# A change to a kernel

A Trainium2 kernel in raw Bass. Each change is traced through the code before it is run; then its result is given, and at the end why.

## The inputs

From the reference program:

~~~python
D_MODEL = 1024
BATCH = 1
SEQ = 256
DEPTH = 1
N_META = 16
ATTN_HEADS = 4
ATTN_HEAD_DIM = 64
ATTN_VALUE_DIM = 2 * ATTN_HEAD_DIM
ATTN_WIDTH = ATTN_HEADS * ATTN_VALUE_DIM
CONV_WIDTH = D_MODEL - ATTN_WIDTH
CONV_K = 3
MIX_WIDTH = ATTN_WIDTH + CONV_WIDTH
IN_PROJ_WIDTH = 3 * ATTN_WIDTH + 3 * CONV_WIDTH
N_EXPERTS = 16
EC_CAPACITY_FACTOR = 2
D_FF_EXPERT = 2 * D_MODEL
ROPE_THETA = 10000.0
Q_BLOCK = 128
NORM_EPS = 1e-6
N_BRANCHES = 4
BRANCH_WIDTH = 512
D_FF = 4 * D_MODEL
DN_HEADS = 4
DN_HEAD_DIM = 128
DN_CONV = 4
DN_CHUNK = 64
MLA_HEADS = 4
MLA_Q_RANK = 256
MLA_KV_RANK = 128
MLA_NOPE = 128
MLA_ROPE = 64
MLA_V = 128
MLA_QK_DIM = MLA_NOPE + MLA_ROPE
SG_GROUPS = 4
SG_GROUP_DIM = 128
SG_CHUNK = 128
FOX_HEADS = 4
FOX_HEAD_DIM = 128
D_IN = sum(IN_SPLITS)
_drawn_inputs = setup_inputs
def setup_inputs(seed=0):
    out = dict(first_inputs(seed))
    for name, value in second_inputs(seed + 1).items():
        if name != "x":
            out[name + "_2"] = value
    return out
def setup_inputs(seed=0):
    import zlib
    import numpy as np
    out = dict(_drawn_inputs(seed))
    spreads = {}
    factors = {'lambda_q1': 8.0,
     'attn_subln_g': 3.729,
     'ffn_norm_g': 3.964,
     'mla_q_norm_g_2': 6.351,
     'mla_kv_norm_g_2': 3.432,
     'mla_qk_q_g_2': 6.075,
     'mla_qk_k_g_2': 6.016,
     'fox_q_norm_g_2': 4.181,
     'fox_k_norm_g_2': 4.613,
     'dn_out_norm_g_2': 3.466,
     'sg_v_norm_g_2': 4.938,
     'sg_b_s_2': 3.411}
    for name, (base, spread) in spreads.items():
        noise = np.random.default_rng([zlib.crc32(name.encode()), seed]).standard_normal(out[name].shape)
        drawn = base * np.exp(spread * noise) if base else spread * noise
        out[name] = __import__('jax').numpy.asarray(drawn.astype(out[name].dtype))
    for name, factor in factors.items():
        out[name] = (out[name] * factor).astype(out[name].dtype)
    return out
~~~

## The kernel

This version passes the check below. Parts that the changes do not touch are left out, as marked.

~~~python
from contextlib import ExitStack
from itertools import cycle
import numpy as np
import concourse.bass as bass
from concourse import mybir
F32 = mybir.dt.float32
F32R = mybir.dt.float32r
I32 = mybir.dt.int32
ALU = mybir.AluOpType
ACT = mybir.ActivationFunctionType
AX = mybir.AxisListType.X
P = 128
D = 1024
# ... lines 14 to 17 left out
EPS = 1e-6
# ... lines 19 to 31 left out
V_N2 = 405
# ... lines 33 to 39 left out
WR = 4
# ... lines 41 to 85 left out
    def mark(self, name, *event, by=1):
        self.count[name] = self.count.get(name, 0) + by
        if not self.final:
            assert event not in self.value, event
        self.value[event] = (name, self.count[name])
        return self.sem(name), by
    def at(self, *event):
        if not self.final:
            return None, 0
        name, n = self.value[event]
        return self.sem(name), n
    def now(self, name):
        return self.sem(name), self.count.get(name, 0)
# ... lines 99 to 101 left out
    def wait_ge(self, sem, value):
        if sem is not None and self.reached.get(sem.name, 0) < value:
            self.e.wait_ge(sem, value)
            self.reached[sem.name] = value
class Rehearsal:
    def then_inc(self, sem, by):
        return self
# ... lines 109 to 113 left out
    def wait_ge(self, sem, value):
        return self
# ... lines 116 to 121 left out
        before, self.held[bank] = self.held.get(bank), tile
        self.where[tile] = bank
        return before
    def of(self, *tile):
        return self.where.get(tile, 0)
# ... lines 127 to 131 left out
class Memory:
    def __init__(self, nc):
        base = -(-nc.sbuf_base // 64) * 64
        nc_top = 57048
        def sb(name, col, cols, dt=F32):
            return nc.alloc_sbuf_tensor_at("sb_" + name, [P, cols], dt, offset=base + 4 * col)[:, :]
        self.cst = cst = sb("cst", 0, NCST)
        self.vec = vec = sb("vec", 992, 416)
        self.gbc = sb("gbc", 1408, 1024)
        hx = 2432
        self.H = sb("H", hx, 3072).rearrange("p (t d) -> p t d", t=3)
# ... lines 143 to 148 left out
        self.ident = cst[:, C_ID:C_ID + 128]
# ... lines 150 to 162 left out
        self.ss, self.rs, self.mhalf = small(4), small(4), small(16)
# ... lines 164 to 169 left out
        self.fr = small(16)
# ... lines 171 to 181 left out
        at = [ring0]
# ... lines 183 to 190 left out
        at[0] = ring0 + 2048 * (WH_SLOT + 2)
# ... lines 192 to 203 left out
        at[0] = mix0
        self.qraw, self.t1, self.t2 = take("qraw", 2 * L, 2), take("t1", 2 * L, 2), take("t2", 2 * L, 2)
        at[0] = ar0
# ... lines 207 to 218 left out
        at[0] = ar0
        self.XG = take("XG", 8 * 576, 8)
        self.S = sb("S", at[0], 2 * NE * CAP, F32R).rearrange("p (a b c) -> p a b c", a=2, b=NE)
        at[0] += 2 * NE * CAP
        self.GA, self.GT = take("GA", 256, 2), take("GT", 256, 2)
        at[0] = ar0 + 6272
# ... lines 225 to 230 left out
        hi = sb("XNhi", xn0, 2048, F32R).rearrange("p (t c) -> p t c", t=2)
        lo = [sb("XNlo0", xn0 + 2048, 1024, F32R), sb("XNlo1", hx + 2048, 1024, F32R)]
        self.XNp = [[hi[:, ti, :] for ti in range(2)], lo]
        at[0] = ring0
        hr = sb("hr", at[0], 4096, F32R).rearrange("p (q c) -> p q c", q=2)
        self.hT = [hr[:, q, :].rearrange("p (k c) -> p k c", k=8) for q in range(2)]
# ... lines 237 to 244 left out
        self.raw = [sb(f"raw{r}", raw0 + 1024 * r, 1024) for r in range(RAW)]
        at[0] = raw0 + 1024 * RAW
        KW = take("KW", NK2 + NW2)
        self.KW, self.KT, self.VW = KW, KW[:, 0:NK2], KW[:, NK2:NK2 + NW2]
        at[0] = ring0 + 2048 * WP_SLOT
        wp = sb("wp", at[0], WR * 2048, F32R).rearrange("p (w q c) -> p w q c", w=WR, q=2)
        self.wp_hi, self.wp_lo = [wp[:, w, 0, :] for w in range(WR)], [wp[:, w, 1, :] for w in range(WR)]
        big0 = at[0] = at[0] + WR * 2048
# ... lines 253 to 261 left out
        self.PT = sb("PT", hx + 2048, 512).rearrange("p (t c) -> p t c", t=2)
        self.CT1 = sb("CT1", hx + 2560, 512).rearrange("p (t c) -> p t c", t=2)
# ... lines 264 to 300 left out
        self.MB = self.KT[:, K_MB:K_MB + 256]
        self.R0 = R4[:, 0:256]
        self.SCs = [KDT[:, 256 * j:256 * j + 256] for j in range(4)]
        self.PTs = [self.SC[:, 0, :], self.SC[:, 1, :], self.PT[:, 0, :], self.PT[:, 1, :]]
        self.MT = NN[:, 0:2048].rearrange("p (m c) -> p m c", m=8)
        self.TM = self.SC
        at[0] = big0
# ... lines 308 to 318 stand in the diff
        c = slice(128 * (j % 2), 128 * (j % 2) + 128)
        w, hi, lo = (v.rearrange("p (k c) -> p k c", k=8) for v in (self.ring[i], self.wh[j % 5], self.ring_lo[i]))
        return w[:, :, c], hi, lo[:, :, c]
    def BT(self, i):
        return self.BTf[:, 1024 * BPOS[i]:1024 * BPOS[i] + 1024].rearrange("p (h c) -> p h c", h=4)
    def gate_room(self, i, m):
        at = (0, 2048, 2048, 0)[i] + m * 256
# ... lines 326 to 338 left out
def pe_program(pe, m, sig, banks):
    e, at, mark = pe.e, sig.at, sig.mark
    PS, ident = m.PS, m.ident
    def room(bank, *tile):
        before = banks.put(bank, *tile)
        if before is not None:
            pe.wait_ge(*at("out", *before))
        return bank
    pe.wait_ge(*at("ident"))
    for ti, (c0, n) in enumerate(TT):
        for half in range(2):
            b = room(2 * ti + half, "hnT1", ti, half)
            pe.wait_ge(*at("xn1", ti))
            for k in range(4):
                c = half * 4 + k
                ins = e.transpose(PS[:, b, k * 128:k * 128 + n], m.XN[0:n, ti, c * 128:c * 128 + 128], ident[0:n, 0:n])
# ... lines 355 to 361 left out
        hi = m.first_piece(j)[1]
# ... lines 363 to 365 left out
        hi, lo = first(j)
        for k in range(8):
            e.matmul(PS[:, b, 0:L], lo[:, k, :], m.hnp[0][:, k, :], start=False, stop=False)
        for ti in range(3):
# ... lines 370 to 379 left out
    for ti in range(3):
# ... lines 381 to 386 left out
    for ti, (c0, n) in enumerate(TT):
# ... lines 388 to 403 left out
        ti, h = divmod(u, 4)
# ... lines 405 to 413 left out
        ti, h = divmod(u, 4)
# ... lines 415 to 421 left out
        ti, h = divmod(u, 4)
# ... lines 423 to 431 left out
    def turn_out(ti):
        c0, n = TT[ti]
        b = room(5 if ti < 2 else 4, "oT", ti)
        pe.wait_ge(*at("o normed", ti))
# ... lines 436 to 451 left out
    def out_tile(ti, db, bank):
# ... lines 453 to 462 left out
        ins.then_inc(*mark("pe_out", "in", "wo", ti, db))
# ... lines 464 to 478 left out
    for c in range(4):
        for g in range(4):
            ch, db = 4 * (g % 2) + c, g // 2
# ... lines 482 to 503 left out
    for ti, (c0, n) in enumerate(TT):
        pe.wait_ge(*at("aff", ti))
        ins = e.transpose(PS[0:16, b, c0:c0 + n], m.af[0:n, ti, :], ident[0:n, 0:n])
# ... lines 507 to 509 left out
    for ti, (c0, n) in enumerate(TT[:2]):
        ins = e.transpose(PS[0:n, b, ti * 16:ti * 16 + 16], m.aT[0:16, c0:c0 + n], ident[0:16, 0:16])
# ... lines 512 to 543 left out
    def gates(p):
        b = room(next(misc), "gt", p)
        for ti in range(2):
            pe.wait_ge(*at("gated", p, ti))
            ins = e.transpose(PS[:, b, ti * 128:ti * 128 + 128], m.GA[:, ti, :], ident)
        ins.then_inc(*mark("pe_moe", "in", "gt", p))
    def scatter(p):
        pe.wait_ge(*at("out", "gt", p))
        pe.wait_ge(*at("out", "y", 2 * p + 1))
        for ti in range(2):
            for db in range(2):
                b = room(next(misc), "sc", p, ti, db)
                e.matmul(PS[:, b, :], m.GT[:, ti, :], m.Y[:, db * 512:db * 512 + 512], start=True, stop=True).then_inc(*mark("pe_moe", "in", "sc", p, ti, db))
    def turn_hidden(ex):
        for q in range(2):
            b = room(next(misc), "ht", ex, q)
            pe.wait_ge(*at("out", "gu", ex, q, 1))
            for i in range(4):
                ins = e.transpose(PS[:, b, i * 128:i * 128 + 128], m.SL[:, q, i * 128:i * 128 + 128], ident)
# ... lines 563 to 588 left out
    def turn_two(src, name):
        for ti in range(2):
            for half in range(2):
                b = room(next(rot), name, ti, half)
                pe.wait_ge(*at(name, ti))
                for k in range(4):
                    c = half * 4 + k
                    ins = e.transpose(PS[:, b, k * 128:k * 128 + 128], src[:, ti, c * 128:c * 128 + 128], ident)
                ins.then_inc(*mark("pe_norm", "in", name, ti, half))
    def normed(name):
        for ti in range(2):
            for half in range(2):
                pe.wait_ge(*at(name + " hi", ti, half))
                pe.wait_ge(*at(name + " lo", ti, half))
# ... lines 603 to 610 left out
        return ins
    def tile_hT(n, *tile):
        v = [x.rearrange("p (k c) -> p k c", k=8) for x in piece(n)]
        b = room(next(rot), *tile)
        return tile3(b, 8, lambda q, k: v[q][:, k, :], lambda q, k: m.hT[q][:, k, :])
    def tile_sides(n, *tile):
# ... lines 617 to 622 stand in the diff
            if k == 0:
                e.matmul(PS[:, b, 0:256], lo[:, 0, :], m.hT[0][:, 0, :], start=False, stop=False)
        return ins
    turn_two(m.XB, "h1")
    normed("h1")
    for i in range(12):
        tile_hT(P_QKV + i, "qkv", i).then_inc(*mark("pe_c_proj", "in", "qkv", i))
    def nat(s):
        g, s4 = divmod(s, 4)
        w = piece(P_NAT + s)
        for k2 in range(2):
            k = 2 * s4 + k2
            for ti in range(2):
                b = room(6 + ti, "nat", g, ti) if k == 0 else 6 + ti
                for q, (p1, p2) in enumerate(PASSES):
                    ins = e.matmul(PS[:, b, :], m.hT[p1][:, k, ti * 128:ti * 128 + 128], w[p2][:, k2 * 512:k2 * 512 + 512],
# ... lines 639 to 644 left out
    def turn4(srcs, after, *tile, rows=128):
        b = room(next(rot), *tile)
        for event in after:
            pe.wait_ge(*at(*event))
        for i, s in enumerate(srcs):
            ins = e.transpose(PS[0:rows, b, i * 128:i * 128 + 128], s, ident)
        return ins
    for ti in range(2):
# ... lines 653 to 674 left out
    for ti in range(2):
        for w, (src, name) in enumerate(((m.N[:, ti, 0:4], "qn"), (m.N[:, ti, 4:8], "kn"), (m.KB[:, ti], "kb"), (m.QD[:, ti], "qd"))):
            turned = [("out", "N", t_, q) for t_ in range(2) for q in range(3)]
            turn4([src[:, h, :] for h in range(4)], [(name, ti), *turned], "T4", ti, w).then_inc(*mark("pe_gdn", "in", "T4", ti, w))
        nat(13 + ti)
    for w, name in ((2, "LT"), (0, "QK")):
        for ti in range(2):
# ... lines 682 to 709 left out
    def sg_mix(ti):
        b = room(next(rot), "sgm", ti)
        pe.wait_ge(*at("sg normed", ti))
# ... lines 713 to 718 left out
    def fox_turn(ti, q):
        turn4([m.F[:, q, ti, 128 * h:128 * h + 128] for h in range(4)], [("fox normed", ti, q)], "ft", ti, q).then_inc(*mark("pe_side", "in", "ft", ti, q))
# ... lines 721 to 772 left out
    for ti in range(2):
# ... lines 774 to 776 left out
        ti, r0 = c // 2, 64 * (c % 2)
# ... lines 778 to 809 left out
        for ti in range(2):
# ... lines 811 to 820 left out
        for ti in range(2):
# ... lines 822 to 839 left out
    def score(u):
        fox, h, ti = UNITS[u]
# ... lines 842 to 849 left out
        else:
            for t_ in range(2):
                for name in ("q1", "q2", "k1", "k2"):
# ... lines 853 to 856 left out
    def turn_scores(u):
        ti = UNITS[u][2]
        b = room(next(rot), "pt", u)
        pe.wait_ge(*at("probs", u))
        for kt in range(ti + 1):
            ins = e.transpose(PS[:, b, kt * 128:kt * 128 + 128], m.SCs[u % 4][:, kt * 128:kt * 128 + 128], ident)
        ins.then_inc(*mark("pe_attn2", "in", "pt", u))
    def value(u):
        fox, h, ti = UNITS[u]
# ... lines 866 to 877 left out
    def key_turn(ti):
        turn4([m.MK[:, ti, h, :] for h in range(4)], [("kgain", ti)], "k1", ti).then_inc(*mark("pe_side", "in", "k1", ti))
        turn4([m.MR[:, ti, h, :] for h in range(4)], [("k rotated", ti)], "k2", ti, rows=64).then_inc(*mark("pe_side", "in", "k2", ti))
# ... lines 881 to 899 left out
    for i in range(4):
        B_ = [m.BH[:, q, i % 2, :].rearrange("p (k c) -> p k c", k=4) for q in range(2)]
        pe.wait_ge(*at("branch hi", i))
        pe.wait_ge(*at("branch lo", i))
        for mo in range(8):
            v = [x.rearrange("p (m k c) -> p m k c", m=2, k=4) for x in piece(P_BRANCH + 4 * i + mo // 2)]
# ... lines 906 to 913 stand in the diff
                                   start=(k == 0 and q == 0), stop=(k == last and q == 2))
                if k == last and (ti, db) != (1, 1):
                    ins.then_inc(*mark("pe_merge", "in", name, ti, db))
        return ins
    mt = [m.hT[0], m.hT[1]]
    for c in range(8):
        w = piece(P_OUT + c)
# ... lines 921 to 928 stand in the diff
        w = piece(P_FF2 + i)
        pe.wait_ge(*at("ff hi", i))
        pe.wait_ge(*at("ff lo", i))
        quad(i, 31, m.fh, w, "ff2").then_inc(*mark("pe_merge", "in", "ff2", 1, 1) if i == 31 else mark("pe_ff", "ff2 used", i))
def act_program(act, m, sig, banks, t):
    e, at, mark, now = act.e, sig.at, sig.mark, sig.now
    PS, H = m.PS, m.H
    e.dma_start(H[:, 0, :], t["x"][:, 0, :]).then_inc(*mark("ld_x0", "x", 0, by=16))
    e.dma_start(H[:, 1, :], t["x"][:, 1, :]).then_inc(*mark("ld_x1", "x", 1, by=16))
    e.dma_start(m.cst[:, 0:256], t["cst"][:, 0:256]).then_inc(*mark("ld_ident", "ident", by=16))
    e.dma_start(H[0:NM, 2, :], t["meta"]).then_inc(*mark("ld_x2", "x", 2, by=16))
    e.dma_start(m.vec[:, 0:NVEC], t["vec"]).then_inc(*mark("ld_vec", "vec", by=16))
    e.dma_start(m.cst[:, 256:], t["cst"][:, 256:]).then_inc(*mark("ld_cst", "rotm", by=16))
    e.dma_start(m.gbc, t["gbc"][0]).then_inc(*mark("ld_gbc", "gbc", 0, by=16))
    for ti, (c0, n) in enumerate(TT):
        act.wait_ge(*at("x", ti))
        act.wait_ge(*now("act_norm"))
        e.activation(m.junk[0:n, :], H[0:n, ti, :], ACT.Square, accum_out=m.ss[0:n, ti:ti + 1]).then_inc(*mark("act_norm", "ss1", ti))
    def first_hi(j):
        w, hi, lo = m.first_piece(j)
# ... lines 949 to 966 left out
    for n in range(8):
# ... lines 968 to 972 left out
        e.mul(m.qraw[:, n % 2, :], PS[:, b, 0:L], 1.0 if n < 4 else 0.125).then_inc(*mark("act_proj", "out", "kq", n))
        first_hi(n + 4)
        if n == 3:
# ... lines 976 to 979 left out
            act.wait_ge(*at("lambda sums"))
            e.activation(m.l3, m.l2, ACT.Exp).then_inc(*mark("act_norm", "lambda exps"))
    for ti, (c0, n) in enumerate(TT):
# ... lines 983 to 998 left out
    def exps(u):
        n = TT[u // 4][1]
        o = 8 * (u % 2)
        for i in range(2):
# ... lines 1003 to 1006 left out
            e.activation(m.Pm[0:n, u % 2, i, :], PS[0:n, b, 0:L], ACT.Exp, bias=m.st[0:n, o + i:o + 1 + i], scale=1.0,
                         accum_out=m.st[0:n, o + 4 + i:o + 5 + i]).then_inc(*mark("act_attn", "out", "s", u, i))
# ... lines 1009 to 1028 left out
    def square(ti):
# ... lines 1030 to 1032 left out
        e.activation(m.junk[0:n, :], H[0:n, ti, :], ACT.Square, accum_out=m.ss[0:n, ti:ti + 1]).then_inc(*mark("act_out", "ss2", ti))
# ... lines 1034 to 1062 left out
    for ti in (0, 2, 1):
# ... lines 1064 to 1066 left out
        e.activation(m.lg[0:n, ti, :], PS[0:n, b, 0:16], ACT.Exp, bias=m.rt[0:n, 4 * ti:4 * ti + 1], scale=1.0,
                     accum_out=m.rt[0:n, 4 * ti + 1:4 * ti + 2]).then_inc(*mark("act_out", "out", "lg", ti))
# ... lines 1069 to 1104 left out
    def turned(name, tmps):
        for ti in range(2):
            for half in range(2):
                act.wait_ge(*at("out", name, ti, half))
                tm = tmps[ti][:, half * 512:half * 512 + 512].rearrange("p (k c) -> p k c", k=4)
                e.copy(m.hT[0][:, half * 4:half * 4 + 4, ti * 128:ti * 128 + 128], tm).then_inc(*mark("act_norm2", name + " hi", ti, half))
    for ti in range(2):
        e.activation(m.sq[ti], H[:, ti, :], ACT.Square, accum_out=m.fr[:, ti:ti + 1]).then_inc(*mark("act_norm2", "sx", ti))
        act.wait_ge(*at("hg", ti))
        e.activation(m.sq[2 + ti], m.XB[:, ti, :], ACT.Square, accum_out=m.fr[:, 2 + ti:3 + ti]).then_inc(*mark("act_norm2", "sy", ti))
    act.wait_ge(*at("h1 scale", 1))
    e.activation(m.XB[:, 1, :], m.XB[:, 1, :], ACT.Copy, scale=m.fr[:, 5:6]).then_inc(*mark("act_norm2", "h1", 1))
# ... lines 1117 to 1136 left out
        for ti in range(2):
# ... lines 1138 to 1153 left out
    e.activation(m.spa, m.spa, ACT.Exp, scale=-1.0).then_inc(*mark("act_gdn", "sp exp"))
    act.wait_ge(*at("out", "nat", 0, 1))
    e.activation(m.beta, m.MS[:, :, 452:456], ACT.Exp, scale=-1.0).then_inc(*mark("act_gdn", "beta exp"))
# ... lines 1157 to 1160 left out
    for ti in range(2):
        act.wait_ge(*at("in", "N", ti, 0))
        e.copy(m.N[:, ti, 0:4, :], PS[:, banks.of("N", ti, 0), :].rearrange("p (g c) -> p g c", g=4)).then_inc(*mark("act_gdn", "out", "N", ti, 0))
    for ti in range(2):
        act.wait_ge(*at("in", "N", ti, 2))
        act.wait_ge(*at("beta"))
        for h in range(4):
            event = ("out", "N", ti, 2) if h == 3 else ("v part", ti, h)
            e.mul(m.N[:, ti, 8 + h, :], PS[:, banks.of("N", ti, 2), 128 * h:128 * h + 128], m.beta[:, ti, h:h + 1]).then_inc(*mark("act_gdn", *event))
# ... lines 1170 to 1174 left out
    def sums(parts, c, *event):
        for g, v in enumerate(parts):
            if g % 4 == 0:
                act.wait_ge(*now("act_sums"))
            said = ("sums", *event) if g == len(parts) - 1 else ("sum", g, *event)
            e.activation(m.JK[:, g % 4, 0:v.shape[1]], v, ACT.Square, accum_out=c[:, g:g + 1]).then_inc(*mark("act_sums", *said))
    for ti in range(2):
# ... lines 1182 to 1189 left out
    for ti in range(2):
# ... lines 1191 to 1194 left out
    for ti in range(2):
        for name, dst, c in (("kg", m.KG, m.bg), ("kd", m.KD, m.ed)):
# ... lines 1197 to 1199 left out
            for h in range(4):
                event = (name, ti) if h == 3 else (name + " part", ti, h)
                e.mul(dst[:, ti, h, :], m.N[:, ti, 4 + h, :], c[:, 4 * ti + h:4 * ti + h + 1]).then_inc(*mark("act_gdn", *event))
    nat(15)
    for ti in range(2):
# ... lines 1205 to 1210 left out
    def gate(n):
# ... lines 1212 to 1224 left out
        e.activation(m.gate_room(n // 8, n % 8), PS[:, banks.of("gate", n), 0:256], ACT.Tanh, scale=0.5).then_inc(*mark("act_gate", "out", "gate", n))
# ... lines 1226 to 1290 left out
        for ti in range(2):
# ... lines 1292 to 1298 left out
        for ti in range(2):
# ... lines 1300 to 1308 left out
    def softmax(u):
# ... lines 1310 to 1313 left out
        e.activation(S_, S_, ACT.Exp, bias=m.sr[:, o:o + 1], scale=1.0, accum_out=m.sr[:, o + 1:o + 2]).then_inc(*mark("act_attn2", "score exp", u))
# ... lines 1315 to 1321 left out
        fox, h, ti = UNITS[u]
# ... lines 1323 to 1330 left out
    def key_turn(ti):
# ... lines 1332 to 1334 left out
        act.wait_ge(*at("in", "k2", ti))
        e.copy(m.K2[0:64, :, tsl], PS[0:64, banks.of("k2", ti), :].rearrange("p (g c) -> p g c", g=4)).then_inc(*mark("act_side", "out", "k2", ti))
    for u in range(16):
# ... lines 1338 to 1341 left out
        if u < 4:
# ... lines 1343 to 1345 left out
            if u % 2 == 0:
                sums([m.MQ[:, ti, h, :] for h in range(4)], m.c4["q", ti], "q", ti)
            else:
                sums([m.MK[:, ti, h, :] for h in range(4)], m.c4["k", ti], "k", ti)
# ... lines 1350 to 1374 left out
            hi(P_BRANCH + 4 * i + s + 3)
        if i < 2:
            branch_hi(i + 2)
    act.wait_ge(*at("in", "br", 3, 7))
    for c in range(8):
        act.wait_ge(*at("MT", 3, c))
# ... lines 1381 to 1395 stand in the diff
    for i in range(32):
        hi(P_FF1 + i + 3)
# ... lines 1398 to 1415 stand in the diff
def first_used(j):
    return ("in", "kq", j) if j < 8 else ("in", "conv", j - 8)
def piece_done(n):
    if n < P_NAT:
        return "in", "qkv", n
    if n < P_GATE:
# ... lines 1422 to 1427 left out
    if n < P_FF1:
        c = n - P_OUT
        return ("in", "h2o", 1, 1) if c == 7 else ("out used", c)
    if n < P_FF2:
        return "in", "ff1", n - P_FF1
    return "ff2 used", n - P_FF2
def dve_program(dve, m, sig, banks, t):
    e, at, mark, now = dve.e, sig.at, sig.mark, sig.now
    PS, H = m.PS, m.H
    mhalf, kk, rr, ang = m.mhalf, m.kk, m.rr, m.ang
    e.memset(mhalf, -0.5).then_inc(*mark("dve_norm", "mhalf"))
    for ti, (c0, n) in enumerate(TT):
        rs = m.rs[0:n, ti:ti + 1]
        dve.wait_ge(*at("ss1", ti))
        e.tensor_scalar(rs, m.ss[0:n, ti:ti + 1], 1.0 / D, EPS, ALU.mult, ALU.add).then_inc(*mark("dve_norm", "ms1", ti))
        dve.wait_ge(*at("rs1", ti))
        e.tensor_scalar(m.XN[0:n, ti, :], H[0:n, ti, :], rs, None, ALU.mult).then_inc(*mark("dve_norm", "xn1", ti))
    dve.wait_ge(*at("vec"))
    for ti, (c0, n) in enumerate(TT):
        for half in range(2):
            dve.wait_ge(*at("in", "hnT1", ti, half))
            src = PS[:, banks.of("hnT1", ti, half), :].rearrange("p (k c) -> p k c", k=4)[:, :, 0:n]
            g = bc(m.vec[:, V_MIXG + half * 4:V_MIXG + half * 4 + 4], 2, n)
            e.tensor_tensor(m.hnT[:, half * 4:half * 4 + 4, c0:c0 + n], src, g, ALU.mult).then_inc(*mark("dve_norm", "out", "hnT1", ti, half))
    def first_lo(j):
        w, hi, lo = m.first_piece(j)
        dve.wait_ge(*at("first hi", j))
        e.tensor_tensor(lo, w, hi.bitcast(F32), ALU.subtract).then_inc(*mark("dve_first", "first lo", j))
    first_lo(0)
    for ti, (c0, n) in enumerate(TT):
        for half in range(2):
            hn, hi, lo = (v[:, half * 4:half * 4 + 4, c0:c0 + n] for v in (m.hnT, *m.hnp))
            dve.wait_ge(*at("hn hi", ti, half))
            e.tensor_tensor(lo, hn, hi.bitcast(F32), ALU.subtract).then_inc(*mark("dve_norm", "hn lo", ti, half))
# ... lines 1462 to 1484 left out
    vl = m.vec[:, V_LAM:V_LAM + 256].rearrange("p (i a d) -> p i a d", i=2, a=2)
# ... lines 1486 to 1488 left out
    e.tensor_reduce(m.l2, lt, AX, ALU.add).then_inc(*mark("dve_norm", "lambda sums"))
# ... lines 1490 to 1508 left out
    e.tensor_tensor(m.lam[:, 0:1], m.l3[:, 1:2], m.l3[:, 0:1], ALU.subtract).then_inc(*mark("dve_rope", "lambda raw"))
# ... lines 1510 to 1518 left out
    def softmax(u):
        ti, h = divmod(u, 4)
# ... lines 1521 to 1530 left out
        e.reciprocal(rowr, rows).then_inc(*mark("dve_attn", "row inverse", u))
# ... lines 1532 to 1564 left out
    def out_sums(ti):
# ... lines 1566 to 1568 left out
        e.tensor_reduce(ss, m.Osq[0:n, :].rearrange("p (h d) -> p h d", h=4), AX, ALU.add).then_inc(*mark("dve_attn", "o sums", ti))
        dve.wait_ge(*now("dve_attn"))
        e.tensor_scalar(sr, ss, 1.0 / 128, EPS, ALU.mult, ALU.add).then_inc(*mark("dve_attn", "o means", ti))
    def out_normed(ti):
        n = TT[ti][1]
        sr = m.osr[0:n, 4 * ti:4 * ti + 4]
        dve.wait_ge(*at("o power", ti))
        o3 = m.O[0:n, ti, :].rearrange("p (h d) -> p h d", h=4)
        e.tensor_tensor(o3, o3, bc(sr, 2, 128), ALU.mult).then_inc(*mark("dve_attn", "o normed", ti))
    def out_turned(ti):
        c0, n = TT[ti]
        dve.wait_ge(*at("in", "oT", ti))
        e.tensor_scalar(m.mixT[:, 0:4, c0:c0 + n], PS[:, banks.of("oT", ti), :].rearrange("p (h c) -> p h c", h=4)[:, :, 0:n],
                        m.vec[:, V_SUB:V_SUB + 1], 0.8, ALU.mult, ALU.mult).then_inc(*mark("dve_attn", "out", "oT", ti))
# ... lines 1583 to 1595 left out
    def normed(ti):
        n = TT[ti][1]
        rs = m.rs[0:n, ti:ti + 1]
        dve.wait_ge(*at("ss2", ti))
        e.tensor_scalar(rs, m.ss[0:n, ti:ti + 1], 1.0 / D, EPS, ALU.mult, ALU.add).then_inc(*mark("dve_out", "ms2", ti))
        dve.wait_ge(*at("rs2", ti))
        dve.wait_ge(*at("gbc", 0))
        e.scalar_tensor_tensor(m.XN[0:n, ti, :], H[0:n, ti, :], rs, m.gbc[0:n, :], ALU.mult, ALU.mult).then_inc(*mark("dve_out", "xn2", ti))
    def normed_lo(ti):
        dve.wait_ge(*at("xn hi", ti))
        e.tensor_tensor(m.XNp[1][ti], m.XN[:, ti, :], m.XNp[0][ti].bitcast(F32), ALU.subtract).then_inc(*mark("dve_out", "xn lo", ti))
# ... lines 1607 to 1611 left out
    def residual(ti):
        for db in range(2):
            hv = H[:, ti, db * 512:db * 512 + 512]
            dve.wait_ge(*at("in", "wo", ti, db))
            e.tensor_tensor(hv, hv, PS[:, banks.of("wo", ti, db), :], ALU.add).then_inc(*mark("dve_out", "out", "wo", ti, db))
# ... lines 1617 to 1636 left out
    for ti in (0, 2, 1):
# ... lines 1638 to 1642 left out
        e.reciprocal(rinv, rsum).then_inc(*mark("dve_out", "aff inverse", ti))
# ... lines 1644 to 1672 left out
        for ti in range(2):
# ... lines 1674 to 1676 left out
    def lo(n):
        if n < P_END:
            dve.wait_ge(*at("hi", n))
            e.tensor_tensor(m.wp_lo[n % WR], m.raw[raw_turn(n) % RAW], m.wp_hi[n % WR].bitcast(F32), ALU.subtract).then_inc(*mark("dve_split", "lo", n))
    def scattered(p):
        for ti in range(2):
            for db in range(2):
                hv = H[:, ti, db * 512:db * 512 + 512]
                dve.wait_ge(*at("in", "sc", p, ti, db))
                e.tensor_tensor(hv, hv, PS[:, banks.of("sc", p, ti, db), :], ALU.add).then_inc(*mark("dve_moe", "out", "sc", p, ti, db))
# ... lines 1687 to 1713 left out
    def turned(name, gcol, tmps):
        for ti in range(2):
            for half in range(2):
                dve.wait_ge(*at("in", name, ti, half))
                tm = tmps[ti][:, half * 512:half * 512 + 512].rearrange("p (k c) -> p k c", k=4)
                src = PS[:, banks.of(name, ti, half), :].rearrange("p (k c) -> p k c", k=4)
                e.tensor_tensor(tm, src, bc(gcol[:, half * 4:half * 4 + 4], 2, 128), ALU.mult).then_inc(*mark("dve_norm2", "out", name, ti, half))
        for ti in range(2):
            tm = tmps[ti][:, 512:1024].rearrange("p (k c) -> p k c", k=4)
            hi, part = (m.hT[q][:, 4:8, ti * 128:ti * 128 + 128] for q in range(2))
            dve.wait_ge(*at(name + " hi", ti, 1))
            e.tensor_tensor(part, tm, hi.bitcast(F32), ALU.subtract).then_inc(*mark("dve_norm2", name + " lo", ti, 1))
    dve.wait_ge(*now("dve_moe"))
    for ti in range(2):
        dve.wait_ge(*at("gbc", 1))
        dve.wait_ge(*at("out", "y", NE - 1))
        e.tensor_tensor(m.XB[:, ti, :], H[:, ti, :], m.gbc, ALU.mult).then_inc(*mark("dve_norm2", "hg", ti))
    for ti in range(2):
        x, y, z = m.fr[:, ti:ti + 1], m.fr[:, 2 + ti:3 + ti], m.fr[:, 4 + ti:5 + ti]
        dve.wait_ge(*at("sx", ti))
        e.tensor_scalar(x, x, 1.0 / D, EPS, ALU.mult, ALU.add).then_inc(*mark("dve_norm2", "mean h", ti))
        dve.wait_ge(*at("power h", ti))
        dve.wait_ge(*at("sy", ti))
        e.scalar_tensor_tensor(z, y, 1.0 / D, x, ALU.mult, ALU.mult).then_inc(*mark("dve_norm2", "mean hg", ti))
        dve.wait_ge(*now("dve_norm2"))
        e.tensor_scalar(z, z, x, EPS, ALU.mult, ALU.add).then_inc(*mark("dve_norm2", "mean hg eps", ti))
        dve.wait_ge(*at("power hg", ti))
        e.tensor_scalar(z, z, x, None, ALU.mult).then_inc(*mark("dve_norm2", "h1 scale", ti))
        if ti == 0:
            dve.wait_ge(*now("dve_norm2"))
            e.tensor_scalar(m.XB[:, 0, :], m.XB[:, 0, :], z, None, ALU.mult).then_inc(*mark("dve_norm2", "h1", 0))
    dve.wait_ge(*at("kw2"))
    turned("h1", m.VW[:, W_N1:W_N1 + 8], m.sq)
    for ti in range(2):
        e.scalar_tensor_tensor(H[:, ti, :], H[:, ti, :], m.fr[:, ti:ti + 1], m.gbc, ALU.mult, ALU.mult).then_inc(*mark("dve_norm2", "residual", ti))
# ... lines 1749 to 1769 left out
    for ti in range(2):
# ... lines 1771 to 1794 left out
    e.reciprocal(beta, beta).then_inc(*mark("dve_gdn", "beta"))
    for ti in range(2):
# ... lines 1797 to 1801 left out
    e.tensor_tensor(m.ed, m.GC[:, 8:16], m.GC[:, 0:8], ALU.subtract).then_inc(*mark("dve_gdn", "ed"))
    dve.wait_ge(*at("eg"))
    e.tensor_tensor(m.bg, beta.rearrange("p t c -> p (t c)"), m.eg, ALU.mult).then_inc(*mark("dve_gdn", "bg"))
    for q in range(2):
        dve.wait_ge(*at("in", "dec", q))
        for r in range(4):
            event = ("out", "dec", q) if r == 3 else ("decay", q, r)
            e.tensor_scalar(m.DT[:, 4 * q + r, :], PS[:, banks.of("dec", q), r * 128:r * 128 + 128],
                            m.GC[:, 4 * q + r:4 * q + r + 1], 0.0, ALU.subtract, ALU.min).then_inc(*mark("dve_gdn", *event))
# ... lines 1811 to 1814 left out
    for ti in range(2):
        c = m.n8[ti]
        s_ = slice(4 * ti, 4 * ti + 4)
        N = m.N
        dve.wait_ge(*at("power", "n8", ti))
        e.tensor_scalar(c[:, 0:4], c[:, 0:4], 128.0 ** -0.5, None, ALU.mult).then_inc(*mark("dve_gdn", "q power", ti))
# ... lines 1821 to 1832 left out
    for ti in range(2):
# ... lines 1834 to 1839 left out
        for ti in range(2):
# ... lines 1841 to 1844 left out
    def latent_norm(ti):
        parts = (("cq", 0, 256, 1.0 / 256), ("ckv", 256, 384, 1.0 / 128), ("kr", 384, 448, None))
        for name, a, z, mean in parts[:2]:
            v = m.MS[:, ti, a:z]
            dve.wait_ge(*at("power", name, ti))
            dve.wait_ge(*at("sums", "kr", ti))
# ... lines 1851 to 1860 left out
    def sg_norm(ti):
        c = m.c4["sg", ti]
        mean_of(c, 1.0 / 128, "sg", ti)
        dve.wait_ge(*at("power", "sg", ti))
# ... lines 1865 to 1876 left out
    def fox_norm(ti, q):
# ... lines 1878 to 1881 left out
        dve.wait_ge(*at("power", name, ti))
        e.tensor_tensor(v4, v4, bc(c, 2, 128), ALU.mult).then_inc(*mark("dve_side", "fox normed", ti, q))
# ... lines 1884 to 1932 left out
    for q in range(2):
        dve.wait_ge(*at("in", "X0", q))
        e.tensor_tensor(m.X[:, 4 * q:4 * q + 4, :], bc(m.ident, 1, 4), PS[:, banks.of("X0", q), :].rearrange("p (r c) -> p r c", r=4), ALU.subtract).then_inc(*mark("dve_gdn", "out", "X0", q))
    dve.wait_ge(*at("level", 0))
    e.tensor_tensor(m.XT, bc(m.ident, 1, 8), m.M[0], ALU.subtract).then_inc(*mark("dve_gdn", "XT 0"))
    dve.wait_ge(*at("sgw"))
    e.tensor_tensor(m.SW, m.SW, bc(tri, 1, 4), ALU.mult).then_inc(*mark("dve_gdn", "SW"))
    for n in range(1, 6):
# ... lines 1941 to 1946 left out
        if n < 5:
            for q in range(2):
                v = m.X[:, 4 * q:4 * q + 4, :]
                dve.wait_ge(*at("in", "dX", n, q))
                e.tensor_tensor(v, v, PS[:, banks.of("dX", n, q), :].rearrange("p (r c) -> p r c", r=4), ALU.subtract).then_inc(*mark("dve_gdn", "out", "dX", n, q))
        for q in range(2):
# ... lines 1953 to 1956 left out
            e.tensor_tensor(v, v, PS[:, banks.of("dXT", n, q), :].rearrange("p (r c) -> p r c", r=4), ALU.subtract).then_inc(*mark("dve_gdn", "out", "dXT", n, q))
# ... lines 1958 to 1961 left out
    for c in range(4):
        ti, r0 = c // 2, 64 * (c % 2)
# ... lines 1964 to 1969 left out
        e.tensor_tensor(m.VN[rows], m.U[rows, 4 * ti:4 * ti + 4, :], PS[rows, banks.of("ws", c), :].rearrange("p (h d) -> p h d", h=4),
                        ALU.subtract).then_inc(*mark("dve_gdn", "out", "ws", c))
# ... lines 1972 to 1992 left out
    def row_decay(h):
        dve.wait_ge(*at("in", "rd", h))
        for ti in range(2):
            nk = 128 * ti + 128
            event = ("out", "rd", h) if ti else ("dm half", h)
            e.scalar_tensor_tensor(m.DM[:, h % 2, ti, 0:nk], PS[:, banks.of("rd", h), 0:nk], m.GC[:, 32 + 4 * ti + h:33 + 4 * ti + h],
                                   m.MB[:, 256 - nk:256], ALU.subtract, ALU.subtract, reverse1=True).then_inc(*mark("dve_attn2", *event))
    def on_norm(ti):
        v, c = m.ON[:, ti], m.c4["on", ti]
        mean_of(c, 1.0 / 128, "on", ti)
        dve.wait_ge(*at("power", "on", ti))
# ... lines 2004 to 2020 left out
    def softmax(u):
        fox, h, ti = UNITS[u]
        nk = 128 * ti + 128
        S_, o = m.SCs[u % 4][:, 0:nk], 3 * (u % 4)
        bias, scale = (m.DM[:, h % 2, ti, 0:nk], 128.0 ** -0.5) if fox else (m.MB[:, 256 - nk:256], 192.0 ** -0.5)
# ... lines 2026 to 2029 left out
        e.scalar_tensor_tensor(S_, PS[:, banks.of("sc2", u), 0:nk], scale, bias, ALU.mult, ALU.add).then_inc(*mark("dve_attn2", "out", "sc2", u))
# ... lines 2031 to 2033 left out
        e.reciprocal(m.sr[:, o + 2:o + 3], m.sr[:, o + 1:o + 2]).then_inc(*mark("dve_attn2", "score inverse", u))
# ... lines 2035 to 2038 left out
    def query_norm(ti):
        dve.wait_ge(*at("power", "q", ti))
        e.tensor_tensor(m.MQ[:, ti], m.MQ[:, ti], bc(m.c4["q", ti], 2, 192), ALU.mult).then_inc(*mark("dve_side", "q scaled", ti))
    def key_power(ti):
        c = m.c4["k", ti]
        dve.wait_ge(*at("sums", "k", ti))
        e.tensor_scalar(c, c, m.c1["kr", ti], None, ALU.add).then_inc(*mark("dve_side", "k sums", ti))
        dve.wait_ge(*now("dve_side"))
        e.tensor_scalar(c, c, 1.0 / 192, EPS, ALU.mult, ALU.add).then_inc(*mark("dve_side", "mean", "k", ti))
    def key_norm(ti):
        c = m.c4["k", ti]
        dve.wait_ge(*at("power", "k", ti))
# ... lines 2051 to 2072 left out
    def branch_lo(i):
# ... lines 2074 to 2076 left out
        e.tensor_tensor(m.BH[:, 1, i % 2, :], m.BTf[:, 1024 * BPOS[i]:1024 * BPOS[i] + 1024], m.BH[:, 0, i % 2, :].bitcast(F32),
                        ALU.subtract).then_inc(*mark("dve_merge", "branch lo", i))
# ... lines 2079 to 2093 left out
                e.scalar_tensor_tensor(m.TM[:, n % 2, :], m.gate_room(i, mo), 1.0, PS[:, banks.of("br", i, mo), 0:256],
                                       ALU.add, ALU.mult).then_inc(*mark("dve_merge", "out", "br", i, mo))
                n += 1
        if i < 2:
            branch_lo(i + 2)
    for c in range(8):
        dve.wait_ge(*at("MT hi", c))
# ... lines 2101 to 2124 stand in the diff
        e.tensor_tensor(m.fh[1][:, i, :], s_, m.fh[0][:, i, :].bitcast(F32), ALU.subtract).then_inc(*mark("dve_ff", "ff lo", i))
    for i in range(32):
        lo(P_FF1 + i + 3)
        r_, s_ = m.RL[:, i % 8, 0, :], m.RL[:, i % 8, 1, :]
        dve.wait_ge(*at("ff right", i))
        e.tensor_tensor(r_, r_, PS[:, banks.of("ff1", i), 0:256], ALU.add).then_inc(*mark("dve_ff", "out", "ff1", i))
        dve.wait_ge(*now("dve_ff"))
# ... lines 2132 to 2145 stand in the diff
    pool.wait_ge(*at("mhalf"))
    for ti, (c0, n) in enumerate(TT):
        rs = m.rs[0:n, ti:ti + 1]
        pool.wait_ge(*at("ms1", ti))
        pool.wait_ge(*now("pool_first"))
        e.tensor_tensor(rs, rs, mhalf[0:n, 0:1], ALU.pow).then_inc(*mark("pool_first", "rs1", ti))
    for n in range(8):
# ... lines 2153 to 2160 left out
    for ti, (c0, n) in enumerate(TT):
        pool.wait_ge(*at("out", "o", ti))
        if ti > 0:
            pool.wait_ge(*at("o sums", ti - 1))
# ... lines 2165 to 2169 left out
        e.tensor_tensor(sr, sr, mhalf[0:n, 0:4], ALU.pow).then_inc(*mark("pool_first", "o power", ti))
    for ti in (0, 2, 1):
# ... lines 2172 to 2175 left out
        e.tensor_tensor(rs, rs, mhalf[0:n, 0:1], ALU.pow).then_inc(*mark("pool_first", "rs2", ti))
    pool.wait_ge(*now("pool_first"))
    pool.wait_ge(*at("in", "sc", 7, 1, 1))
    for ti in range(2):
        x, z = m.fr[:, ti:ti + 1], m.fr[:, 4 + ti:5 + ti]
        pool.wait_ge(*at("mean h", ti))
        pool.wait_ge(*now("pool_norm"))
        e.tensor_tensor(x, x, mhalf[:, 0:1], ALU.pow).then_inc(*mark("pool_norm", "power h", ti))
        pool.wait_ge(*at("mean hg eps", ti))
        pool.wait_ge(*now("pool_norm"))
        e.tensor_tensor(z, z, mhalf[:, 0:1], ALU.pow).then_inc(*mark("pool_norm", "power hg", ti))
    def first_half_lo(name, tmps):
        for ti in range(2):
            tm = tmps[ti][:, 0:512].rearrange("p (k c) -> p k c", k=4)
            hi, part = (m.hT[q][:, 0:4, ti * 128:ti * 128 + 128] for q in range(2))
            pool.wait_ge(*at(name + " hi", ti, 0))
            pool.wait_ge(*now("pool_norm"))
            e.tensor_tensor(part, tm, hi.bitcast(F32), ALU.subtract).then_inc(*mark("pool_norm", name + " lo", ti, 0))
    first_half_lo("h1", m.sq)
    e.memset(m.cb[:, :, 0:3], 0.0).then_inc(*mark("pool_norm", "cb zero"))
    def power(c, G, *event):
        pool.wait_ge(*at("mean", *event))
        pool.wait_ge(*now("pool_side"))
        e.tensor_tensor(c, c, mhalf[:, 0:G], ALU.pow).then_inc(*mark("pool_side", "power", *event))
    for ti in range(2):
        power(m.n8[ti], 8, "n8", ti)
# ... lines 2202 to 2205 left out
    for ti in range(2):
# ... lines 2207 to 2209 left out
    for n in range(1, 6):
# ... lines 2211 to 2217 left out
        if n == 1:
            for ti in range(2):
                power(m.c1["cq", ti], 1, "cq", ti)
                power(m.c1["ckv", ti], 1, "ckv", ti)
        elif n == 2:
            for ti in range(2):
                power(m.c4["sg", ti], 4, "sg", ti)
        elif n == 3:
            power(m.c4["fq", 0], 4, "fq", 0)
        elif n == 4:
            power(m.c4["fq", 1], 4, "fq", 1)
        else:
            power(m.c4["fk", 0], 4, "fk", 0)
    power(m.c4["fk", 1], 4, "fk", 1)
    for ti in range(2):
        power(m.c4["on", ti], 4, "on", ti)
    gq, gk = VW[:, W_QG:W_QG + 192], VW[:, W_KG:W_KG + 192]
    def rope_nat(x, ti, *event):
# ... lines 2236 to 2240 left out
        for i, (a, b) in enumerate(((x1, cs), (x2, sn), (x2, cs), (x1, sn))):
            pool.wait_ge(*now("pool_side"))
            e.tensor_tensor(w[i], a, b, ALU.mult).then_inc(*mark("pool_side", "turned part", i, *event))
        pool.wait_ge(*now("pool_side"))
        e.tensor_tensor(x1, w[0], w[1], ALU.subtract).then_inc(*mark("pool_side", "turned first", *event))
# ... lines 2246 to 2260 left out
    power(m.c4["q", 0], 4, "q", 0)
    query_norm(0)
    power(m.c4["k", 0], 4, "k", 0)
    key_norm(0)
    power(m.c4["q", 1], 4, "q", 1)
    query_norm(1)
    power(m.c4["k", 1], 4, "k", 1)
    key_norm(1)
    n = 0
    for i in range(1, 4):
        for mo in range(8):
            pool.wait_ge(*at("out", "br", i, mo))
# ... lines 2273 to 2284 stand in the diff
    e.dma_start(m.invf, t["kw2"][:, K_INV:K_INV + 32]).then_inc(*mark("ld_pos", "invf", by=16))
    def used(i):
        if i < 4:
            return "in", "kq", 2 * i + 1
        if i < 6:
            return "in", "V", 2
# ... lines 2291 to 2295 left out
    def freed(i):
# ... lines 2297 to 2309 left out
        if s < 17:
            return [("in", "o", 2), ("out", "conv", 11), ("o sums", 2)]
        return [("in", "wo", 1, 1), ("meta rows",)]
    def fetch(i, src):
# ... lines 2314 to 2317 left out
        elif i == 1:
            sp.wait_ge(*at("ident"))
            sp.wait_ge(*at("vec"))
            sp.wait_ge(*at("x", 2))
            sp.wait_ge(*at("rotm"))
        for event in freed(i):
# ... lines 2324 to 2366 left out
        m.PS = ctx.enter_context(nc.psum_tensor("PS", [P, 8, 512], F32))
        sig = Signals(lambda name: ctx.enter_context(nc.semaphore(name)))
        banks = Banks()
# ... lines 2370 to 2392 left out
def pack_T(w):
    K, N = w.shape
    return np.ascontiguousarray(w.reshape(K // 128, 128, N // 256, 256).transpose(2, 1, 0, 3)).reshape(N // 256, 128, -1)
def pack_N(w):
    K, N = w.shape
# ... lines 2398 to 2403 left out
def pack_R(w):
    K, N = w.shape
# ... lines 2406 to 2478 left out
~~~

## The check

Each version is built for the chip and then run in the instruction-level simulator with its race detector on. The run must end, and the outputs must be finite and agree with the reference within bounds. A version can fail by a data race, a semaphore race, a deadlock, NaN or inf, wrong values, a read of memory that it has not written, or a refusal by the build. The simulator fills memory that was never written with NaN and refuses most reads of bytes that still belong to an earlier tile.

## Change 1, to the kernel above

~~~diff
--- before.py
+++ after.py
@@ -308,11 +308,10 @@
         fh = sb("fh", at[0], 16384, F32R).rearrange("p (q m c) -> p q m c", q=2, m=32)
         self.fh = [fh[:, q] for q in range(2)]
         late = sb("late", late0, 7168)
-        self.XB2 = late[:, 0:2048].rearrange("p (t c) -> p t c", t=2)
-        self.tmp2 = [late[:, 2048:3072], late[:, 6144:7168]]
         self.RL = late[:, 3072:7168].rearrange("p (j q c) -> p j q c", j=8, q=2)
         assert late0 + 7168 <= raw0 and big0 + 16384 <= nc_top
-        self.JK = sb("JK", big0 + 16384, 4 * 256).rearrange("p (g c) -> p g c", g=4)
+        self.JKf = sb("JK", big0 + 16384, 1024)
+        self.JK = self.JKf.rearrange("p (g c) -> p g c", g=4)
         assert big0 + 16384 + 4 * 256 <= nc_top
     def first_piece(self, j):
         i = j // 2 if j < 8 else 6 + (j - 8) // 2
@@ -617,6 +616,8 @@
         hi, lo = (x.rearrange("p (k c) -> p k c", k=8) for x in piece(n))
         b = room(next(rot), *tile)
         for k in range(8):
+            pe.wait_ge(*at("h2 hi", k))
+            pe.wait_ge(*(at("out", "h2", k // 2) if k % 2 else at("h2 lo", k)))
             if k > 0:
                 e.matmul(PS[:, b, 0:256], lo[:, k, :], m.hT[0][:, k, :], start=False, stop=False)
             ins = e.matmul(PS[:, b, :], hi[:, k, :], m.hT2[:, k, :, :], start=(k == 0), stop=(k == 7))
@@ -906,8 +907,8 @@
             b = room(next(four), "br", i, mo)
             tile3(b, 4, lambda q, k: v[q][:, mo % 2, k, :], lambda q, k: B_[q][:, k, :]).then_inc(*mark("pe_merge", "in", "br", i, mo))
     def quad(k, last, acts, w, name):
-        for ti in range(2):
-            for db in range(2):
+        for db in range(2):
+            for ti in range(2):
                 b = room(4 + 2 * ti + db, name, ti, db) if k == 0 else 4 + 2 * ti + db
                 for q, (p1, p2) in enumerate(PASSES):
                     ins = e.matmul(PS[:, b, :], acts[p1][:, k, ti * 128:ti * 128 + 128], w[p2][:, db * 512:db * 512 + 512],
@@ -921,8 +922,14 @@
         pe.wait_ge(*at("MT hi", c))
         pe.wait_ge(*at("MT lo", c))
         quad(c, 7, mt, w, "h2o").then_inc(*mark("pe_merge", "in", "h2o", 1, 1) if c == 7 else mark("pe_merge", "out used", c))
-    turn_two(m.XB2, "h2")
-    normed("h2")
+    for j in range(4):
+        b = room(j, "h2", j)
+        for k2 in range(2):
+            for ti in range(2):
+                pe.wait_ge(*at("out", "h2o", ti, j // 2))
+                c = 256 * j + 128 * k2
+                ins = e.transpose(PS[:, b, 256 * k2 + 128 * ti:256 * k2 + 128 * ti + 128], m.H[:, ti, c:c + 128], ident)
+        ins.then_inc(*mark("pe_norm", "in", "h2", j))
     for i in range(32):
         tile_sides(P_FF1 + i, "ff1", i).then_inc(*mark("pe_ff", "in", "ff1", i))
     for i in range(32):
@@ -1381,15 +1388,14 @@
         e.mul(m.hT[0][:, c, :], m.MT[:, c, :], 0.5).then_inc(*mark("act_merge", "MT hi", c))
     for c in range(8):
         hi(P_OUT + c + 3)
-    act.wait_ge(*at("in", "h2o", 1, 1))
-    for ti in range(2):
-        for db in range(2):
-            act.wait_ge(*at("out", "h2o", ti, db))
-            e.activation(m.RL[:, 2 * ti + db, :, :].rearrange("p q c -> p (q c)"), H[:, ti, db * 512:db * 512 + 512], ACT.Square,
-                         accum_out=m.fr[:, 8 + 2 * ti + db:9 + 2 * ti + db]).then_inc(*mark("act_norm2", "s2", ti, db))
-    act.wait_ge(*at("h2 scale", 1))
-    e.activation(m.XB2[:, 1, :], H[:, 1, :], ACT.Copy, scale=m.fr[:, 10:11]).then_inc(*mark("act_norm2", "h2", 1))
-    turned("h2", m.tmp2)
+    for k in range(8):
+        act.wait_ge(*at("in", "h2", k // 2))
+        act.wait_ge(*at("in", "h2o", 1, 1))
+        e.mul(m.hT[0][:, k, :], PS[:, banks.of("h2", k // 2), 256 * (k % 2):256 * (k % 2) + 256],
+              m.vec[:, V_N2 + k:V_N2 + k + 1]).then_inc(*mark("act_norm2", "h2 hi", k))
+    def row_sums(ti):
+        act.wait_ge(*now("act_sums"))
+        e.activation(m.JKf, H[:, ti, :], ACT.Square, accum_out=m.fr[:, 8 + ti:9 + ti]).then_inc(*mark("act_sums", "sums", "h2", ti))
     def hidden_hi(i):
         act.wait_ge(*at("squared", i))
         e.copy(m.fh[0][:, i, :], m.RL[:, i % 8, 1, :]).then_inc(*mark("act_ff", "ff hi", i))
@@ -1398,18 +1404,16 @@
         act.wait_ge(*at("in", "ff1", i))
         if i >= 8:
             act.wait_ge(*at("ff lo", i - 8))
-        else:
-            act.wait_ge(*now("act_norm2"))
-            act.wait_ge(*at("h2 lo", 1, 0))
-            act.wait_ge(*at("h2 lo", 1, 1))
         e.copy(m.RL[:, i % 8, 0, :], PS[:, banks.of("ff1", i), 256:512]).then_inc(*mark("act_ff", "ff right", i))
         if i > 0:
             hidden_hi(i - 1)
+        if i in (4, 6):
+            row_sums(i // 2 - 2)
     hidden_hi(31)
     for i in range(32):
         hi(P_FF2 + i + 3)
-    for ti in range(2):
-        for db in range(2):
+    for db in range(2):
+        for ti in range(2):
             act.wait_ge(*at("out", "ff2", ti, db))
             e.dma_start(t["out"][:, ti, db * 512:db * 512 + 512], H[:, ti, db * 512:db * 512 + 512]).then_inc(*mark("st_out", "stored", ti, db, by=16))
     act.wait_ge(*at("stored", 1, 1))
@@ -2101,24 +2105,18 @@
         e.scalar_tensor_tensor(m.hT[1][:, c, :], m.MT[:, c, :], 0.5, m.hT[0][:, c, :].bitcast(F32), ALU.mult, ALU.subtract).then_inc(*mark("dve_merge", "MT lo", c))
     for c in range(8):
         lo(P_OUT + c + 3)
-    for ti in range(2):
-        for db in range(2):
+    for db in range(2):
+        for ti in range(2):
             hv = H[:, ti, db * 512:db * 512 + 512]
             dve.wait_ge(*at("in", "h2o", ti, db))
             dve.wait_ge(*at("residual", ti))
             e.tensor_tensor(hv, hv, PS[:, banks.of("h2o", ti, db), :], ALU.add).then_inc(*mark("dve_merge", "out", "h2o", ti, db))
-    for ti in range(2):
-        x, y = m.fr[:, 8 + 2 * ti:9 + 2 * ti], m.fr[:, 9 + 2 * ti:10 + 2 * ti]
-        dve.wait_ge(*at("s2", ti, 1))
-        e.tensor_scalar(x, x, y, None, ALU.add).then_inc(*mark("dve_norm2", "s2 sum", ti))
-        dve.wait_ge(*now("dve_norm2"))
-        e.tensor_scalar(x, x, 1.0 / D, EPS, ALU.mult, ALU.add).then_inc(*mark("dve_norm2", "mean h2", ti))
-        dve.wait_ge(*at("power h2", ti))
-        if ti == 0:
-            e.tensor_scalar(m.XB2[:, 0, :], H[:, 0, :], x, None, ALU.mult).then_inc(*mark("dve_norm2", "h2", 0))
-        else:
-            e.tensor_copy(m.fr[:, 10:11], x).then_inc(*mark("dve_norm2", "h2 scale", 1))
-    turned("h2", m.vec[:, V_N2:V_N2 + 8], m.tmp2)
+    for k in range(8):
+        j = k // 2
+        event = ("out", "h2", j) if k % 2 else ("h2 lo", k)
+        dve.wait_ge(*at("h2 hi", k))
+        e.scalar_tensor_tensor(m.hT[1][:, k, :], PS[:, banks.of("h2", j), 256 * (k % 2):256 * (k % 2) + 256], m.vec[:, V_N2 + k:V_N2 + k + 1],
+                               m.hT[0][:, k, :].bitcast(F32), ALU.mult, ALU.subtract).then_inc(*mark("dve_norm2", *event))
     def hidden_lo(i):
         s_ = m.RL[:, i % 8, 1, :]
         dve.wait_ge(*at("ff hi", i))
@@ -2132,14 +2130,21 @@
         e.scalar_tensor_tensor(s_, r_, 0.0, r_, ALU.max, ALU.mult).then_inc(*mark("dve_ff", "squared", i))
         if i > 0:
             hidden_lo(i - 1)
+        if i in (8, 10):
+            r = m.fr[:, 4 + i // 2:5 + i // 2]
+            dve.wait_ge(*at("sums", "h2", i // 2 - 4))
+            e.tensor_scalar(r, r, 1.0 / D, EPS, ALU.mult, ALU.add).then_inc(*mark("dve_norm2", "mean h2", i // 2 - 4))
+            dve.wait_ge(*now("dve_norm2"))
+            e.reciprocal(r, r).then_inc(*mark("dve_norm2", "h2 scale", i // 2 - 4))
     hidden_lo(31)
     for i in range(32):
         lo(P_FF2 + i + 3)
-    for ti in range(2):
-        for db in range(2):
+    for db in range(2):
+        for ti in range(2):
             hv = H[:, ti, db * 512:db * 512 + 512]
             dve.wait_ge(*at("in", "ff2", ti, db))
-            e.tensor_tensor(hv, hv, PS[:, banks.of("ff2", ti, db), :], ALU.add).then_inc(*mark("dve_ff", "out", "ff2", ti, db))
+            dve.wait_ge(*at("h2 scale", ti))
+            e.scalar_tensor_tensor(hv, PS[:, banks.of("ff2", ti, db), :], m.fr[:, 8 + ti:9 + ti], hv, ALU.mult, ALU.add).then_inc(*mark("dve_ff", "out", "ff2", ti, db))
 def pool_program(pool, m, sig, banks, t):
     e, at, mark, now = pool.e, sig.at, sig.mark, sig.now
     mhalf, KT, VW = m.mhalf, m.KT, m.VW
@@ -2273,12 +2278,6 @@
             pool.wait_ge(*now("pool_merge"))
             e.tensor_tensor(m.MT[:, mo, :], m.MT[:, mo, :], m.TM[:, n % 2, :], ALU.add).then_inc(*mark("pool_merge", "MT", i, mo))
             n += 1
-    for ti in range(2):
-        x = m.fr[:, 8 + 2 * ti:9 + 2 * ti]
-        pool.wait_ge(*at("mean h2", ti))
-        pool.wait_ge(*now("pool_norm"))
-        e.tensor_tensor(x, x, mhalf[:, 0:1], ALU.pow).then_inc(*mark("pool_norm", "power h2", ti))
-    first_half_lo("h2", m.tmp2)
 def sp_program(sp, m, sig, banks, t):
     e, at, mark = sp.e, sig.at, sig.mark
     e.dma_start(m.posi, t["pos"]).then_inc(*mark("ld_pos", "positions", by=16))
~~~

### Trace

1. Hunks in order.
   - Memory: `XB2` and `tmp2` go; `JKf` [128,1024] is the flat form of `JK`.
   - `tile_sides`: per-k waits on "h2 hi" and on "h2 lo" or "out h2".
   - `quad`: db becomes the outer loop, banks still `4 + 2 * ti + db`.
   - PE: eight-chunk transpose of raw `H` into banks 0 to 3 replaces `turn_two`/`normed`.
   - ACT: "h2 hi" k from PSUM to `hT[0]`; `row_sums`; removed RL waits; store order.
   - DVE: residual order; "h2 lo"/"out h2" into `hT[1]`; reciprocal of the mean at i = 8 and 10; scaled final add.
   - Pool: "power h2" and `first_half_lo("h2")` go.

2. Does moving the norm past the FFN keep the values? Formerly ff1 saw r·H·g with r = (mean+eps)^-0.5. Now it sees H·g. The hidden value is `max(r_,0)*r_`, so a positive row factor leaves as r², and ff2 is linear. `tensor_scalar(r, r, 1.0 / D, EPS, mult, add)` followed by `reciprocal` gives 1/(mean+eps) = r². The final line computes PSUM·fr + H. The scale sits on partitions that are tokens of tile ti, which matches `m.fr[:, 8 + ti:9 + ti]`. The algebra agrees.

3. `quad` order: (0,0), (1,0), (0,1), (1,1). The last is still (1,1), whose mark is left to the caller, and `(ti, db) != (1, 1)` marks the other three. The DVE residual loop takes the same order. Banks are 4, 6, 5, 7, keyed by tile, so no name moves.

4. Transposes: j = 0 gives c = 0 and 128, waits for out h2o (0,0) and (1,0), and fills columns 0:128, 128:256, 256:384, 384:512 of bank 0. For j = 3, c = 768 and 896, db 1. Chunk k then sits at `256 * (k % 2)` of bank k//2 with both token tiles adjacent, matching `hT[0][:, k, :]` of 256 tokens. `room(j, ...)` waits for the earlier holder's "out". The mark follows the fourth transpose, so all four writes precede any reader.

5. Can `hT` be overwritten too early? ACT waits "in h2o 1 1", after the last quad of c = 7. MATMULs complete in program order by the Trainium skill's TensorE page, so all reads of `mt` are over. DVE follows "h2 hi" k, so `hT[1]` inherits that order. "MT lo" read `hT[0]` before the quad that waited for it. Closed.

6. Event names: DVE marks k = 0, 2, 4, 6 as "h2 lo" k and k = 1, 3, 5, 7 as "out h2" 0 to 3. PE asks for "h2 lo" at even k and "out h2" k//2 at odd k, so every name exists once and the counts rise. At k = 0 both halves of `hT2[:, 0]` are ready before the first matmul, including the extra `hT[0][:, 0, :]` one; the flags are unchanged.

7. Does ff1 reuse a bank still being read? Each "out h2" j is DVE's odd-k read, which waited on ACT's odd-k read. ACT's even read and DVE's even read came earlier on their in-order queues, so `room` covers all four readers. The rotation's bank list is left out, but any holder found is waited for.

8. Bank sharing inside h2: ACT k = 1 waits only "in h2" 0 and h2o. DVE k = 0 waits only "h2 hi" 0. Is anything ordering ACT's read of bank 0 columns 256:512 against DVE's read of columns 0:256? No wait does; the same holds for j = 1, 2, 3. Both accesses are reads of disjoint bytes, so no value depends on their order. The Trainium skill's PSUM page nevertheless states that on silicon ScalarE and VectorE reading one bank and quadrant together collide. Whether the check's detector counts an unordered read pair is not printed. This stays the open risk.

9. RL without the old waits: ACT's first write, i = 0, comes after "in ff1" 0. PE issued that matmul group only after out h2 3, which follows DVE's earlier work and all "out h2o". The aliases `XB2` and `tmp2` no longer exist. From i = 8, "ff lo" i-8 guards the slot. Closed.

10. `row_sums`: at i = 4 and 6 ACT reads finished `H`, ordered through in ff1. `JKf` has 1024 columns, exactly the former 4·256, and `now("act_sums")` orders the earlier JK writes. Writes go to fr 8 and 9. DVE at i = 8 and 10 forms slices 4+4 = 8 and 4+5 = 9 and waits sums 0 and 1. ACT produces them four trips earlier without needing DVE's later trip, so there is no cycle. A completion wait separates the mean from the reciprocal, and "h2 scale" ti precedes the use.

11. H's final write: row sums and transposes have finished through "h2 scale" and in ff2. The ACT stores wait "out ff2" in the new order and the last wait reaches the whole st_out count.

12. Operand legality: `e.mul` takes a [P,1] scale as the `m.beta` line does, reading PSUM. The DVE forms have one PSUM tensor and one SBUF tensor, within the limit the PSUM page gives. The V_N2 columns 405 to 412 fit 416. The pieces: hi for P_FF1+2 is issued before h2 and needs "out used" 6, and the next needs h2o (1,1), both already produced ahead of ff1.

13. Weighing: data, names, counts and algebra close. The riskiest new access is the paired bank read of step 8; its bytes are disjoint and read-only, and release of the bank is closed by DVE's odd-k "out h2" increment. The forecast is a pass, with a bank conflict report as the chief alternative.

Verdict before the run: it passes the check (chance of passing: 66 in 100).

### Result

The version failed with a data race.

~~~text
PsumBankConflict: PSUM bank conflict (core 0): DVE READ(PS) and the earlier Activation READ(PS) both use PSUM bank 0, partitions 0-31, and nothing orders them: the earlier instruction is Activation instruction #591 and engine DVE is only synchronized with Activation instructions through #590.
Prior Instruction I-2211 : ACT Activation out=[dt.float32r@sb_hr_117_set+256:[[4096, 128], [1, 256]]] in=[dt.float32@PS_set+256:[[4096, 128], [1, 256]], 0, dt.float32@sb_vec_50_set+406:[[416, 128], [1, 1]], 0] func=ActivationFunctionType.Identity  update:S[act_norm2]++1
Current Instruction I-4128 : DVE TensorScalarPtr wait:S[act_norm2]>=10 out=[dt.float32r@sb_hr_117_set+2048:[[4096, 128], [1, 256]]] in=[dt.float32@PS_set:[[4096, 128], [1, 256]], dt.float32@sb_vec_50_set+405:[[416, 128], [1, 1]], dt.float32@sb_hr_117_set:[[4096, 128], [1, 256]]] op0=AluOpType.mult reverse0=False op1=AluOpType.subtract reverse1=False apply_transpose=False is_tensor_scalar_addr=False is_scalar_tensor_tensor=True is_tensor_tensor_scan=False negate_second_output=False  update:S[dve_norm2]++1
~~~

## Trying a fix

Step 8 found it: Activation instruction #591 is "h2 hi" 1, reading bank 0 from column 256, while DVE's "h2 lo" 0 waits for `act_norm2` 10 only, which covers #590. DVE must wait for the odd-k ACT read of its bank; banks 1 to 3 need the same.

~~~diff
--- before.py
+++ after.py
@@ -2115,5 +2115,5 @@
         j = k // 2
         event = ("out", "h2", j) if k % 2 else ("h2 lo", k)
-        dve.wait_ge(*at("h2 hi", k))
+        dve.wait_ge(*at("h2 hi", 2 * j + 1))
         e.scalar_tensor_tensor(m.hT[1][:, k, :], PS[:, banks.of("h2", j), 256 * (k % 2):256 * (k % 2) + 256], m.vec[:, V_N2 + k:V_N2 + k + 1],
                                m.hT[0][:, k, :].bitcast(F32), ALU.mult, ALU.subtract).then_inc(*mark("dve_norm2", *event))
~~~

Both ACT reads of bank j now precede both DVE reads of it, for all four banks, and ACT's next chunk lies in another bank. ACT's "h2 hi" never waits for DVE's "h2 lo", so no cycle forms. No count, event or address changes. The remaining risk is a fault hidden behind this one: left-out bank rotation, moved weight waits, or rounding from the deferred norm. Those paths traced closed, so a pass is likelier. Chance of passing: 87 in 100.

The patched version passed the check.

The run confirms that one changed wait removes the reported conflict and that no second fault shows under the check; the patched version was not run on a chip. The forecast's "Those paths traced closed" said too much: the trace gave only the algebra of the deferred norm, not its rounding, and the list behind `rot` and the body of `hi` are in left-out lines, so there the pass is the evidence. The patch cures the fault: each DVE read of banks 0 to 3 now follows both ACT reads of its bank. It gives up the overlap of DVE's even-k step with ACT's odd-k step; the rest of the change stays.

## Why change 1 failed

The deciding rule is on the Trainium skill's PSUM page: no two of TensorE, ScalarE and VectorE may access one bank and quadrant at once, read against read and disjoint columns included. Before the change only DVE read the h2 banks. It wrote them, multiplied by the gain, to `tmp2`, and ACT took its operand from there after "out h2", so the two engines had no PSUM bank in common here.

On a chip an overlap of the two reads would be harmful: that page reports error 1004 and mostly wrong data for colliding readers.

The trace in hindsight. Step 8 found the exact pair and then let it go: "Both accesses are reads of disjoint bytes, so no value depends on their order." That contradicts the PSUM page it cited in the next sentence, by which colliding readers mostly get wrong data. Leaving the detector's treatment of read pairs as unknown was weak ground for a pass, because the check includes a race detector and the chip rule was explicit.

Step 13 repeated the error by counting it in the pair's favour that "its bytes are disjoint and read-only". What it said of bank release is true, but DVE's odd-k "out h2" increment orders the bank's readers against PE's next write, not ACT against DVE.

Step 9 said that PE "issued that matmul group only after out h2 3": `tile_sides` now waits per k, so its k = 7 matmuls at the latest come after that wait. The mark "in ff1" 0 is on the last matmul, so the step's conclusion holds.

To carry over. When a change lets two of TensorE, ScalarE and VectorE use one PSUM bank, check that waits on completion, direct or through a chain, order every pair of their accesses that share a 32-partition quadrant of it. This includes two reads, and accesses to disjoint columns.
